# A change to a kernel

A Trainium2 kernel in Tile. Each change is traced through the code before it is run; then its result is given, and at the end why.

## The inputs

From the reference program:

~~~python
D_MODEL = 1024
BATCH = 1
SEQ = 1024
DEPTH = 2
ATTN_HEADS = 8
ATTN_KV_HEADS = 2
ATTN_HEAD_DIM = D_MODEL // ATTN_HEADS
ATTN_WIDTH = ATTN_HEADS * ATTN_HEAD_DIM
ATTN_KV_WIDTH = ATTN_KV_HEADS * ATTN_HEAD_DIM
ATTN_ROT_DIM = ATTN_HEAD_DIM // 4
IDX_HEADS = 8
IDX_DIM = 64
IDX_ROT_DIM = IDX_DIM // 4
INDEX_TOPK = 256
Q_BLOCK = 128
ROPE_THETA = 500000.0
GDN_HEADS = 8
GDN_DK = 128
GDN_DV = 128
GDN_QK_WIDTH = GDN_HEADS * GDN_DK
GDN_WIDTH = GDN_HEADS * GDN_DV
GDN_QKV_WIDTH = 2 * GDN_QK_WIDTH + GDN_WIDTH
CONV_K = 4
CHUNK = 64
N_BRANCH = 2
NORM_EPS = 1e-6
IN_SPLITS = [
    ATTN_WIDTH,
    ATTN_KV_WIDTH,
    ATTN_KV_WIDTH,
    ATTN_WIDTH,
    IDX_HEADS * IDX_DIM,
    IDX_DIM,
    IDX_HEADS,
    GDN_QKV_WIDTH,
    GDN_WIDTH,
    GDN_HEADS,
    GDN_HEADS,
    N_BRANCH * D_MODEL,
]
IN_COLS = sum(IN_SPLITS)
IN_SPLIT_IDX = [sum(IN_SPLITS[:i + 1]) for i in range(len(IN_SPLITS) - 1)]
kernel_name = "hybrid_dsa_gated_deltanet_parallel"
def setup_inputs(seed: int = 0) -> dict:
    key = jax.random.key(seed)
    ks = jax.random.split(key, 12)
    x = jax.random.normal(ks[0], (BATCH, SEQ, D_MODEL), jnp.float32)
    positions = jnp.broadcast_to(jnp.arange(SEQ, dtype=jnp.int32), (BATCH, SEQ))
    norm_gain = 1.0 + 0.02 * jax.random.normal(ks[1], (DEPTH, D_MODEL), jnp.float32)
    w_in = jax.random.normal(ks[2], (DEPTH, D_MODEL, IN_COLS), jnp.float32) * D_MODEL ** -0.5
    conv_w = jax.random.normal(ks[3], (DEPTH, CONV_K, GDN_QKV_WIDTH), jnp.float32) * CONV_K ** -0.5
    a_log = jnp.log(jax.random.uniform(ks[4], (DEPTH, GDN_HEADS), jnp.float32, 1.0, 16.0))
    dt = jnp.exp(jax.random.uniform(ks[5], (DEPTH, GDN_HEADS), jnp.float32,
                                    math.log(1e-3), math.log(1e-1)))
    dt_bias = dt + jnp.log(-jnp.expm1(-dt))
    gdn_norm_gain = 1.0 + 0.02 * jax.random.normal(ks[6], (DEPTH, GDN_DV), jnp.float32)
    idx_k_gain = 1.0 + 0.02 * jax.random.normal(ks[7], (DEPTH, IDX_DIM), jnp.float32)
    w_out = jax.random.normal(ks[8], (DEPTH, D_MODEL, D_MODEL), jnp.float32) * D_MODEL ** -0.5
    final_gain = 1.0 + 0.02 * jax.random.normal(ks[9], (D_MODEL,), jnp.float32)
    return {"x": x, "positions": positions, "norm_gain": norm_gain, "w_in": w_in,
            "conv_w": conv_w, "a_log": a_log, "dt_bias": dt_bias,
            "gdn_norm_gain": gdn_norm_gain, "idx_k_gain": idx_k_gain,
            "w_out": w_out, "final_gain": final_gain}
def setup_inputs(seed=0):
    import zlib
    import numpy as np
    out = dict(_drawn_inputs(seed))
    spreads = {}
    factors = {'norm_gain': 3.334, 'gdn_norm_gain': 6.059, 'idx_k_gain': 8.0, 'final_gain': 2.848}
    for name, (base, spread) in spreads.items():
        noise = np.random.default_rng([zlib.crc32(name.encode()), seed]).standard_normal(out[name].shape)
        drawn = base * np.exp(spread * noise) if base else spread * noise
        out[name] = __import__('jax').numpy.asarray(drawn.astype(out[name].dtype))
    for name, factor in factors.items():
        out[name] = (out[name] * factor).astype(out[name].dtype)
    return out
~~~

## The kernel

This version passes the check below. Parts that the changes do not touch are left out, as marked.

~~~python
import itertools
import math
from contextlib import ExitStack, contextmanager
import numpy as np
import concourse.bass as bass
import concourse.tile as tile
from concourse import mybir
from concourse._compat import with_exitstack
import concourse._compat as _compat
def _warn_once_fixed(msg, *args, **kwargs):
    kwargs.pop("level", None)
_compat.warn_once_per_call_stack = _warn_once_fixed
_compat.log.warn_once_per_call_stack = _warn_once_fixed
try:
    bass.log.warn_once_per_call_stack = _warn_once_fixed
except Exception:
    pass
F32 = mybir.dt.float32
F32R = mybir.dt.float32r
F16 = mybir.dt.float16
BF16 = mybir.dt.bfloat16
I32 = mybir.dt.int32
AF = mybir.ActivationFunctionType
OP = mybir.AluOpType
AX = mybir.AxisListType
PSUM = bass.MemoryType.PSUM
DRAM = bass.MemoryType.DRAM
P = 128
S = 1024
D = 1024
T = S // P
KT = D // P
HEADS = 8
KVH = 2
GROUP = HEADS // KVH
IDXH = 8
IDXD = 64
TOPK = 256
EPS = 1e-6
THETA = 500000.0
C_Q, C_K, C_V, C_ZA, C_IDX, C_QKVB, C_ZB, C_BETA, C_GA, C_GB = (
    0, 1024, 1280, 1536, 2560, 3144, 6216, 7240, 7256, 8280)
IDXW = 600
BIG = 3.0e38
MASKED = -1.0e30
SEL = list(range(TOPK // P, T))
SEL_STAGES = [([5], [4, 3, 2]), ([7], [6])]
SHARE, SCORE_COST, SEL_COST = 2.0, 1.5, 1.4
GATES = (4, 1, 1, 1, 1)
GATED = (0, HEADS - 1, HEADS)
FIRST = 2
LATER = 1
BETWEEN = 4
WARM = 8
LAG = 2
AHEAD, PLANNED, BEHIND = 1000, 2000, -10
AT_DECAYS, AT_EXP, AT_KEYS, AT_QUERIES, AT_PRODUCTS, AT_ROW, AT_DECAYED, AT_VALUES = (
    76, (126, 130, 134, 138), (100, 106), (142, 147), (151, 155, 159, 163), 152, 184, (204, 210))
AT_SECOND, AT_PAIRS, AT_CHUNKS, AT_NORMS, AT_OUTPUTS = 38, 336, 374, 537, (546, 552)
AT_SQUARES, AT_SUMS, AT_ROOTS, AT_GAINS, AT_SCALED = 187, (458, 537), 550, (541, 545), (610, 616)
STEP_PAIRS, STEP_CHUNKS = 6, 7
def instead(stack, then):
    stack.close()
    then()
    yield 0.0
def ap(t, offset, dims):
    return bass.AP(tensor=t.tensor, offset=t.offset + offset, ap=dims)
def interleave(gens):
    gens = list(gens)
    while gens:
        for g in list(gens):
            try:
                yield next(g)
            except StopIteration:
                gens.remove(g)
class Trunk:
    def __init__(self, ctx, tc, args):
# ... lines 78 to 81 left out
        self.const = ctx.enter_context(tc.tile_pool(name="const", bufs=1))
        self.dram = ctx.enter_context(tc.tile_pool(name="scratch", bufs=1, space=DRAM))
        self.small = ctx.enter_context(tc.tile_pool(name="small", bufs=2))
        self.quads = ctx.enter_context(tc.tile_pool(name="edge", bufs=1)).tile([P, 32], F32, name="edge")
        self.act = ctx.enter_context(tc.tile_pool(name="act", bufs=1))
        self.wp = ctx.enter_context(tc.tile_pool(name="bulk", bufs=1))
        self.tags, self.turn = {}, 0
        self.beside, self.credit = None, 0.0
        self.ahead, self.scored = {}, False
        self.plan, self.count, self.act_last = [], 0, None
        ctx.enter_context(self.banks(acc=(1, 2), tr=(1, 2)))
    @contextmanager
    def banks(self, **tags):
        with self.tc.tile_pool(name="psum", bufs=1, space=PSUM) as pool:
            self.tags.update({k: (pool, *v) for k, v in tags.items()})
            yield
            for k in tags:
                del self.tags[k]
    def bank(self, tag):
        if tag == "acc" and "more" in self.tags:
            self.turn = (self.turn + 1) % 3
            tag = "more" if self.turn == 0 else tag
        pool, n, bufs = self.tags[tag]
        return pool.tile([P, 512 * n], F32, name=tag, bufs=bufs)
    def tr(self):
        return self.bank("tr")
    def rsqrt(self, v, n, y=None, rows=P):
        nc = self.nc
        if y is None:
            y = self.small.tile([P, n], F32, name="rs_y")[:rows]
        t = self.small.tile([P, n], F32, name="rs_t")[:rows]
# ... lines 113 to 120 left out
    def split(self, hi, lo, src):
        self.nc.scalar.copy(hi, src)
        self.nc.vector.tensor_sub(lo, src, hi.bitcast(F32))
    def identity(self):
        nc = self.nc
        self.ident = self.const.tile([P, P], F32, name="ident")
        nc.gpsimd.memset(self.ident, 0.0)
        nc.gpsimd.affine_select(self.ident, self.ident, pattern=[[-1, P]], compare_op=OP.not_equal, fill=1.0,
                                base=0, channel_multiplier=1)
    def warm_up(self):
        pt = self.tr()
        for _ in range(WARM):
            self.nc.tensor.matmul(pt, self.ident, self.ident[:, None, :].to_broadcast([P, 4, P]), start=True, stop=True)
    def constants(self, first):
        nc, c = self.nc, self.const
        self.ones = c.tile([P, P], F32, name="ones")
        nc.gpsimd.memset(self.ones, 1.0)
        def tri(name, fill_in, fill_out, cm, step, base, dtype=F32):
            m = c.tile([P, P], dtype, name=name)
            nc.gpsimd.memset(m, fill_in)
            nc.gpsimd.affine_select(m, m, pattern=[[step, P]], compare_op=OP.is_ge, fill=fill_out, base=base,
                                    channel_multiplier=cm)
            return m
        self.tri_in = tri("tri_in", 1.0, 0.0, -1, 1, 0)
        self.tri_out = tri("tri_out", 1.0, 0.0, 1, -1, -1)
        self.tri_mid = c.tile([P, P], F32, name="tri_mid")
# ... lines 147 to 149 left out
        self.causal01 = c.tile([P, 2 * P], BF16, name="causal01")
# ... lines 151 to 153 left out
        self.xinit = c.tile([P, 8, 32], F32, name="xinit")
# ... lines 155 to 165 left out
        for l in range(self.depth):
            rows = first.tile([P, P], F32, name="rows", bufs=2)
# ... lines 168 to 171 left out
            f = c.tile([P, 97], F32, name=f"feat{l}")
# ... lines 173 to 175 left out
            g = c.tile([P, IDXD], F32, name=f"ig{l}")
            nc.sync.dma_start(out=g, in_=ap(self.idx_gain[l], 0, [[0, P], [1, IDXD]]))
            self.ig.append(g)
            al = c.tile([P, 8], F32, name=f"al{l}")
# ... lines 180 to 183 left out
            db = c.tile([P, 8], F32, name=f"db{l}")
            nc.sync.dma_start(out=db, in_=ap(self.dt_bias[l], 0, [[0, P], [1, 8]]))
            self.dtb.append(db)
    def rope_tables(self):
# ... lines 188 to 193 left out
        self.cos = c.tile([P, T, n], F32, name="cos")
        self.sin = c.tile([P, T, n], F32, name="sin")
        with self.tc.tile_pool(name="rope", bufs=1) as w:
            pos_i = w.tile([P, T], I32, name="pos_i")
            nc.sync.dma_start(out=pos_i, in_=self.positions.rearrange("b (t p) -> p (b t)", p=P))
            pos = w.tile([P, T], F32, name="pos")
            nc.vector.tensor_copy(pos, pos_i)
            inv = w.tile([P, n], F32, name="inv")
            for i, f in enumerate(freqs):
                nc.gpsimd.memset(inv[:, i:i + 1], float(f))
            r = w.tile([P, T, n], F32, name="r")
            nc.vector.tensor_mul(r, pos[:, :, None].to_broadcast([P, T, n]), inv[:, None, :].to_broadcast([P, T, n]))
            k = w.tile([P, T, n], F32, name="k")
# ... lines 207 to 214 left out
            t = w.tile([P, T, n], F32, name="t")
# ... lines 216 to 223 left out
    def rope(self, pool, v, tok, which, heads, eng=None):
# ... lines 225 to 231 left out
        a = pool.tile(shape, F32, name="rope_a", bufs=2)
        b = pool.tile(shape, F32, name="rope_b", bufs=2)
# ... lines 234 to 239 left out
    def make_h(self, pool, xs, gain, ht, ts):
        nc = self.nc
        ssq = self.small.tile([P, len(ts)], F32, name="n_ssq", bufs=4)
        for i, t in enumerate(ts):
            junk = pool.tile([P, D], F32, name="sq_junk", bufs=2)
# ... lines 245 to 247 left out
        for i, t in enumerate(ts):
            hn = pool.tile([P, D], F32, name="hn", bufs=2)
# ... lines 250 to 258 left out
    def tick(self, mm):
        if self.beside is None:
            return
        self.credit += SHARE
        with self.tc.issue_after(mm.ins):
            while self.credit > 0 and self.beside is not None:
                cost = next(self.beside, None)
                if cost is None:
                    self.beside, self.credit = None, 0.0
                else:
                    self.credit -= cost
    def at(self, pos, step):
        self.plan.append((pos, len(self.plan), step))
# ... lines 272 to 284 left out
    def w_tiles(self, srcs, n):
        nc, pool = self.nc, self.wp
        raw = pool.tile([P, 512], F32, name="w_raw", bufs=3)
        for o, w, a in srcs:
            dst = raw[:, o:o + w]
            if len(a.shape) == 3:
                dst = dst.rearrange("p (k c) -> p k c", k=a.shape[1])
            nc.sync.dma_start(out=dst, in_=a)
        hi = pool.tile([P, 512], F32R, name="w_hi", bufs=KT)
        lo = pool.tile([P, 512], F32R, name="w_lo", bufs=KT)
        self.split(hi[:, :n], lo[:, :n], raw[:, :n])
        return hi, lo
    def token_weights(self, w, pieces, now=True):
        def tiles():
            for k in range(KT):
                srcs, o = [], 0
                for c0, width in pieces:
                    srcs.append((o, width, w[k * P:(k + 1) * P, c0:c0 + width]))
                    o += width
                yield self.w_tiles(srcs, o)
        ws, gen = [], tiles()
        if now:
            ws.extend(gen)
        return ws, sum(x[1] for x in pieces), gen
    def proj_tokens(self, weights, act, evac, t0=0, tag=lambda t: "acc", then=None, lead=False):
        nc = self.nc
        ws, n, _ = weights
        order = [(t, k) for t in range(t0, T) for k in range(KT)]
        if then:
            order.sort(key=lambda x: (x[0], x[1]) if x[0] < T - 2 else (T - 2, x[1] + LAG * (x[0] == T - 1)))
        if lead:
            order.sort(key=lambda x: (t0, x[1] + LAG * (x[0] > t0)) if x[0] < t0 + 2 else (t0 + 2, 0))
        acc = {}
        for t, k in order:
            if t not in acc:
                acc[t] = self.bank(tag(t))
            ts = slice(t * P, (t + 1) * P)
            for i, (a, b) in enumerate(((act[0], 0), (act[0], 1), (act[1], 0))):
                mm = nc.tensor.matmul(acc[t][:, :n], a[:, k, ts], ws[k][b][:, :n], start=k == 0 and i == 0,
                                      stop=k == KT - 1 and i == 2)
            if then and t == T - 1:
                then[0].append(next(then[2]))
            if k == KT - 1:
                evac(t, acc.pop(t)[:, :n])
            if k % 4 == 3:
                self.tick(mm)
    def feat_weights(self, w, c0):
        return list(self.feat_tiles(w, c0))
    def feat_tiles(self, w, c0):
        for g in range(2):
            src = w[4 * g * P:4 * (g + 1) * P, c0:c0 + P].rearrange("(k p) c -> p k c", p=P)
            yield self.w_tiles([(0, 512, src)], 512)
    def proj_feat(self, ws, half, act, evac, tag="acc"):
        hs = slice(half * 512, half * 512 + 512)
        acc = self.bank(tag if isinstance(tag, str) else next(tag))[:, :512]
        for k in range(KT):
            cs = slice((k % 4) * P, (k % 4 + 1) * P)
            for i, (a, b) in enumerate(((0, 0), (0, 1), (1, 0))):
                mm = self.nc.tensor.matmul(acc, ws[k // 4][a][:, cs], act[b][:, k, hs], start=k == 0 and i == 0,
                                           stop=k == KT - 1 and i == 2)
                self.count += 1
                if not (k == KT - 1 and i == 2):
                    self.planned(mm.ins)
# ... lines 348 to 352 left out
    def token_phase(self, l, ip, ht, first):
# ... lines 354 to 356 left out
        self.ya = dr.tile([HEADS, P, S], F32, name="ya_gate")
        self.qs = dr.tile([S, D], F32, name="qs")
        self.ks = dr.tile([S, 256], F32, name="ks")
        self.vs = dr.tile([S, 256], F32, name="vs")
        self.masks = {t: dr.tile([P, (t + 1) * P], BF16, name=f"mask{t}") for t in SEL}
        raw = ip.tile([P, T, IDXW], F32, name="idx_raw")
        copy = lambda t, a, o: nc.scalar.copy(raw[:, t, o:o + 300], a)
        def evac(t, a, chunk):
            st = ip.tile([P, 512], F32, name="stage", bufs=3)
            nc.scalar.copy(st, a)
            rows = slice(t * P, (t + 1) * P)
            heads = 4 if chunk < 2 else 2
            v = st[:, :heads * P].rearrange("p (o h d) -> p o h d", o=1, d=P)
            self.rope(ip, v, slice(t, t + 1), self.rope_a, heads, nc.gpsimd)
            if chunk < 2:
                nc.gpsimd.dma_start(out=self.qs[rows, chunk * 512:chunk * 512 + 512], in_=st)
            else:
                nc.gpsimd.dma_start(out=self.ks[rows], in_=st[:, :256])
                nc.gpsimd.dma_start(out=self.vs[rows], in_=st[:, 256:])
        qkv = [self.token_weights(w, [(512 * ch, 512)], False) for ch in range(3)]
        second = self.token_weights(w, [(C_IDX, 300)], False)
        self.proj_tokens(first, ht, lambda t, a: copy(t, a, 300), then=second)
        if l == 0:
            with tc.tile_pool(name="rows", bufs=1) as p:
                self.constants(p)
        self.proj_tokens(second, ht, lambda t, a: copy(t, a, 0), SEL[0], then=qkv[0], lead=True)
        with tc.tile_pool(name="decay", bufs=1) as p:
            self.decays(l, p, raw)
        with tc.tile_pool(name="sel", bufs=1) as p, self.banks(wide=(2, 2)), ExitStack() as scoring:
            ps = scoring.enter_context(tc.tile_pool(name="tok", bufs=1))
            scores = {t: p.tile([P, (t + 1) * P], F32, name=f"scores{t}") for t in SEL}
            select = interleave([self.select(p, i, scores, *st) for i, st in enumerate(SEL_STAGES)])
            def signs():
                self.scored = True
                self.sp = scoring.enter_context(tc.tile_pool(name="signs", bufs=1))
            self.beside = itertools.chain(self.index_scores(l, ps, raw, scores), instead(scoring, signs), select)
            turns = itertools.cycle(("acc", "wide"))
            gates = [itertools.chain(*(self.feat_tiles(w, c + f * P) for f in range(2) for c in (C_ZA, C_GA)))]
            gates = [[], None, gates[0]]
            for ch in range(3):
                self.proj_tokens(qkv[ch], ht, lambda t, a: evac(t, a, ch),
                                 tag=lambda t: next(turns) if self.scored else "acc",
                                 then=qkv[ch + 1] if ch < 2 else gates, lead=ch > 0)
            for f in range(2):
# ... lines 401 to 403 left out
            self.scored = False
            for _ in self.beside or ():
                pass
            self.beside = None
    def decays(self, l, p, raw):
        nc = self.nc
        sm = self.small
        shape = [P, T, 8]
        mk = lambda n: sm.tile(shape, F32, name=n, bufs=1)
        self.beta = mk("beta")
        nc.scalar.activation(self.beta, raw[:, :, 584:592], AF.Exp, scale=-1.0)
        nc.vector.tensor_scalar(self.beta, self.beta, 1.0, None, op0=OP.add)
        nc.vector.reciprocal(self.beta, self.beta)
        z, u, w1, d, q = (p.tile(shape, F32, name=f"sp_{i}") for i in range(5))
        nc.vector.tensor_add(z, raw[:, :, 592:600], self.dtb[l][:, None, :].to_broadcast(shape))
        nc.vector.tensor_scalar(u, z, -1.0, None, op0=OP.mult)
        nc.vector.tensor_tensor(u, u, z, op=OP.min)
# ... lines 421 to 423 left out
        nc.scalar.activation(w1, w1, AF.Ln)
        nc.vector.tensor_scalar(q, d, 2.0 ** -24, None, op0=OP.max)
        nc.vector.reciprocal(q, q)
        nc.vector.tensor_mul(q, q, u)
# ... lines 428 to 431 left out
        g = p.tile(shape, F32, name="g")
        nc.vector.scalar_tensor_tensor(g, z, 0.0, w1, op0=OP.max, op1=OP.add)
        nc.vector.tensor_mul(g, g, self.nexpa[l][:, None, :].to_broadcast(shape))
        g2 = g.rearrange("p t h -> p (t h)")
        pt = self.tr()
        for i, m in enumerate((self.tri_in, self.tri_out, self.tri_mid, self.ones)):
            nc.tensor.matmul(pt[:, 64 * i:64 * i + 64], m, g2, start=True, stop=True)
        self.egc, self.egs, self.ngm, self.egt = mk("egc"), mk("egs"), mk("ngm"), mk("egt")
# ... lines 440 to 447 left out
        row = p.tile([64, 2, P], F32, name="row")
        nc.vector.tensor_copy(row[:, 0], pr[:64, :P])
        nc.scalar.activation(row[:, 1], pr[:64, P:2 * P], AF.Exp)
        self.rows = self.dram.tile([2, T, 8, P], F32, name="rows")
        nc.sync.dma_start(out=self.rows.rearrange("a t h c -> (t h) a c"), in_=row)
    def index_scores(self, l, p, raw, scores):
        nc = self.nc
        shape = [P, T, 8]
        wi = self.small.tile(shape, F32, name="w_idx", bufs=1)
        nc.vector.tensor_scalar(wi, raw[:, :, 576:584], IDXH ** -0.5 * IDXD ** -0.5, None, op0=OP.mult)
        kn2 = p.tile([P, T, 2, IDXD], F32, name="relu", bufs=3)
        kn = kn2[:, :, 0]
        sq = p.tile([P, T, IDXD], F32, name="relu", bufs=3)
        kr = raw[:, :, 512:576]
        nc.vector.tensor_mul(sq, kr, kr)
        ssq = self.small.tile([P, T], F32, name="k_ssq")
# ... lines 464 to 471 left out
        kh = p.tile([P, S], F32R, name="k_hi")
        kl = p.tile([P, S], F32R, name="k_lo")
        for half in range(2):
# ... lines 475 to 479 left out
            self.split(kh[:, hs], kl[:, hs], pt)
        t0 = SEL[0]
        q4 = raw[:, t0:, 0:512].rearrange("p t (h d) -> p t h d", d=IDXD)
        self.rope(p, q4, slice(t0, T), self.rope_i, IDXH)
        def queries(t):
            qh, ql = (p.tile([P, IDXH // 2, P], F32R, name=nm, bufs=2) for nm in ("qi_hi", "qi_lo"))
            pt = self.tr()
            for i in range(IDXH // 2):
                nc.tensor.transpose(pt[:, i * P:(i + 1) * P], raw[:, t, i * P:(i + 1) * P], self.ident)
            self.split(*(a.rearrange("p h t -> p (h t)") for a in (qh, ql)), pt)
            return qh, ql
        later = queries(t0)
        yield SCORE_COST
        for t in SEL:
            qh, ql = later
            n = (t + 1) * P
            sc = scores[t]
            parts = [slice(o, min(o + 512, n)) for o in range(0, n, 512)]
            some = 2 if n <= 512 else 1
            for i in range(0, IDXH // 2, some):
                rel = [p.tile([P, some, n], F32, name="relu", bufs=3) for _ in range(2)]
                ps = [self.bank("wide") for _ in range(2)]
                for u in range(some):
                    for cols in parts:
                        o = slice(512 * u + cols.start, 512 * u + cols.stop)
                        for j, (a, b) in enumerate(((qh, kh), (qh, kl), (ql, kh))):
                            for half in range(2):
                                rows = slice(IDXD * half, IDXD * half + IDXD)
                                nc.tensor.matmul(ps[half][:, o], a[rows, i + u], b[rows, cols], start=j == 0,
                                                 stop=j == 2)
                for half in range(2):
                    if some == 2:
                        nc.scalar.activation(rel[half], ps[half].rearrange("p (u c) -> p u c", u=2)[:, :, :n], AF.Relu)
                    else:
                        nc.scalar.activation(rel[half][:, 0], ps[half][:, :n], AF.Relu)
                for u in range(some):
                    for half in range(2):
# ... lines 517 to 523 left out
                if i + some == 2 and t + 1 < T:
                    later = queries(t + 1)
                yield SCORE_COST * 2 * n * some / S
            nc.vector.tensor_tensor(sc[:, n - P:n], sc[:, n - P:n], self.causal_sel, op=OP.min)
    def select(self, p, which, scores, on_dve, on_act):
        nc = self.nc
        blocks, n_dve = on_dve + on_act, len(on_dve)
        nb = len(blocks)
        sc = [scores[t] for t in blocks]
        mk = lambda n, dt=F32: p.tile([P, 4], dt, name=f"{n}{which}")[:, :nb]
        cnt, tau, dec = mk("t_cnt"), mk("t_tau"), mk("t_dec", I32)
        bits, cand, neg, neg1 = mk("t_bits", I32), mk("t_cand", I32), mk("t_neg", I32), mk("t_neg1", I32)
        f = lambda a, i: a[:, i:i + 1].bitcast(F32)
        def count(i, thr, op):
            junk = p.tile([P, S + 32], F16, name="t_junk", bufs=1)
            nc.vector.tensor_scalar(junk[:, :sc[i].shape[1]], sc[i], thr, 0.0, op0=op, op1=OP.add,
                                    accum_out=cnt[:, i:i + 1])
        for i in range(nb):
            count(i, 0.0, OP.is_ge)
            n = sc[i].shape[1]
            nc.vector.memset(tau[:, i:i + 1], float(n - TOPK if i < n_dve else n - 2 * TOPK))
# ... lines 545 to 547 left out
        nc.vector.tensor_scalar(bits, bits, 1 << 30, None, op0=OP.bitwise_or)
        yield SEL_COST
        for b in range(30, -1, -1):
            for i in range(n_dve, nb):
                n = sc[i].shape[1]
                junk = self.sp.tile([P, S], F16, name="t_sign", bufs=6)
                nc.scalar.activation(junk[:, :n], sc[i], AF.Sign, bias=f(bits, i), scale=-1.0,
                                     accum_out=cnt[:, i:i + 1])
            for i in range(n_dve):
                count(i, f(bits, i), OP.is_lt)
            nc.vector.scalar_tensor_tensor(cand, neg1 if b else neg, max(b - 1, 0), bits, op0=OP.logical_shift_left,
                                           op1=OP.bitwise_xor)
            nc.vector.tensor_tensor(dec, cnt, tau, op=OP.is_gt)
            nc.vector.scalar_tensor_tensor(bits, dec, b, cand, op0=OP.logical_shift_left, op1=OP.bitwise_xor)
            yield SEL_COST
        lo, far = mk("t_lo", I32), mk("t_far", I32)
        nc.vector.tensor_scalar(lo, bits, 0xFFFF, None, op0=OP.bitwise_and)
# ... lines 565 to 577 left out
        nc.vector.tensor_tensor(up, bits, step, op=OP.bitwise_xor)
        yield SEL_COST
        nc.vector.memset(cnt[:, :n_dve], 0.0)
        for i in range(n_dve, nb):
            count(i, f(up, i), OP.is_ge)
        nc.vector.tensor_scalar(dec, cnt, float(TOPK), None, op0=OP.is_ge)
        nc.vector.tensor_scalar(dec, dec, -1.0, None, op0=OP.mult)
        nc.vector.tensor_tensor(dec, dec, step, op=OP.bitwise_and)
        nc.vector.tensor_tensor(bits, bits, dec, op=OP.bitwise_xor)
        yield SEL_COST
        eqs, less = mk("t_eqs"), mk("t_less")
        sg = [None] * nb
        def signs(i):
            sg[i] = self.sp.tile([P, S], F16, name="t_sign", bufs=6)[:, :sc[i].shape[1]]
            nc.scalar.activation(sg[i], sc[i], AF.Sign, bias=f(bits, i), scale=-1.0, accum_out=cnt[:, i:i + 1])
        signs(0)
        for i, t in enumerate(blocks):
            n = (t + 1) * P
            if i + 1 < nb:
                signs(i + 1)
            eq = p.tile([P, S], F16, name="t_eq", bufs=1)[:, :n]
            run = p.tile([P, S + 32], F16, name="t_junk", bufs=1)[:, :n]
# ... lines 600 to 604 left out
            nc.vector.tensor_mul(run, run, eq)
            nc.vector.tensor_tensor(run, run, sg[i], op=OP.max)
            msk = scores[t].bitcast(BF16)[:, :n]
            nc.vector.tensor_scalar(msk, run, 0.0, MASKED, op0=OP.is_gt, op1=OP.mult)
            nc.gpsimd.dma_start(out=self.masks[t], in_=msk)
            yield SEL_COST
    def gated(self, l, ht, cz, cg, tag="acc", dst=None):
        nc = self.nc
        w, p = self.w_in[l], self.wp
        ws = self.ahead.pop(cz, None) or [self.feat_weights(w, c) for c in (cz, cg)]
        for half in range(2):
            b = p.tile([P, 512], F32, name="gate", bufs=2) if dst is None else dst[:, 512 * half:512 * half + 512]
            for i in range(2):
                def evac(hs, acc):
                    th = p.tile([P, 512], F32, name="th", bufs=2)
                    self.act_last = nc.scalar.activation(th, acc, AF.Tanh, scale=0.5).ins
                    nc.vector.scalar_tensor_tensor(b, th, 1.0, b if i else acc, op0=OP.add, op1=OP.mult)
                self.proj_feat(ws[i], half, ht, evac, tag)
            yield b
    def gate_a(self, l, ht, f, tag="acc", then=None, dst=None):
        for _ in self.gate_steps(l, ht, f, tag, then, dst):
            pass
    def gate_steps(self, l, ht, f, tag, then=None, dst=None):
        for half, b in enumerate(self.gated(l, ht, C_ZA + f * P, C_GA + f * P, tag, dst)):
            self.stored = self.nc.sync.dma_start(out=self.ya[f, :, 512 * half:512 * half + 512], in_=b).ins
            if half == 0 and then is not None:
                self.ahead[C_ZA + then * P] = [self.feat_weights(self.w_in[l], c + then * P) for c in (C_ZA, C_GA)]
            yield
    def feature_phase(self, l, ht):
        nc, tc = self.nc, self.tc
        self.yb = self.dram.tile([HEADS, P, S], F32, name="yb")
        self.turn = 0
        with tc.tile_pool(name="early", bufs=1) as pe, tc.tile_pool(name="decays", bufs=1) as pd, \
                tc.tile_pool(name="late", bufs=1) as pl, tc.tile_pool(name="keys", bufs=1) as pk, \
                tc.tile_pool(name="feat", bufs=1) as p, self.banks(ch=(1, 2), oc=(1, 1), more=(1, 1)):
            self.pe, self.pd, self.pk = pe, pd, pk
            self.pl = pl
            XF = pl.tile([P, T, 64], F32, name="xf")
            self.xps = [pe.tile([P, S + 4], F32, name=f"xp{i}") for i in range(2)]
# ... lines 644 to 646 left out
            for h in range(HEADS + 1):
# ... lines 648 to 653 left out
                if h in GATED:
                    i = 1 + GATED.index(h)
                    for f in range(sum(GATES[:i]), sum(GATES[:i + 1])):
                        dst = None if h < HEADS else p.tile([P, S], F32, name="kf", bufs=3)
# ... lines 658 to 687 left out
    def zeros(self, a):
        with self.tc.issue_after(self.behind):
            self.nc.vector.memset(a, 0.0)
    def decays_load(self, p, hd):
        nc, h = self.nc, hd["h"]
        E = hd["H"] = self.pd.tile([P, T, P], F32, name="H", bufs=2)
        with self.tc.issue_after((self.stored, self.taken, self.back)[min(h, 2)]):
            nc.sync.dma_start(out=E, in_=ap(self.rows, h * P, [[0, P], [8 * P, T], [1, P]]))
        masked = nc.gpsimd.affine_select(E, E, pattern=[[0, T], [1, P]], compare_op=OP.is_ge, fill=MASKED, base=0,
                                         channel_multiplier=-1)
        qe = hd["qe"] = self.pe.tile([P, S], F32, name="qe", bufs=1)
        queue, prior = (nc.sync, self.back) if h == 1 else (nc.gpsimd, masked.ins)
        with self.tc.issue_after(prior):
            queue.dma_start(out=qe.rearrange("p (t c) -> p t c", c=P),
                            in_=ap(self.rows, (T * 8 + h) * P, [[0, P], [8 * P, T], [1, P]]))
    def decays_exp(self, hd, first):
        for c in (first, first + 1):
            self.nc.scalar.activation(hd["H"][:, c], hd["H"][:, c], AF.Exp, bias=self.ngm[:, c, hd["h"]:hd["h"] + 1])
    def conv(self, l, p, ht, hd, name, base, bufs):
        nc = self.nc
        feat = self.feat[l]
        dst = hd[name] = p.tile([P, S], F32, name=name, bufs=bufs)
# ... lines 710 to 713 left out
        def evac(hs, acc):
            o = hs.start
            nc.scalar.copy(xp[:, 4 + o:516 + o], acc)
            self.act_last = nc.scalar.activation(dst[:, hs], acc, AF.Copy, scale=cw(3)).ins
# ... lines 718 to 729 left out
    def turned(self, src, half):
        pt = self.tr()
        for i in range(4):
            c = 4 * half + i
            self.nc.tensor.transpose(pt[:, i * P:(i + 1) * P], src[:, c * P:(c + 1) * P], self.ident)
        return pt
    def squares(self, pt, ssq):
        junk = self.wp.tile([P, 512], F32, name="th", bufs=2)
        self.nc.scalar.activation(junk, pt, AF.Square)
        self.nc.vector.tensor_reduce(ssq, junk.rearrange("p (c d) -> p c d", c=4), axis=AX.X, op=OP.add)
    def gdn_keys(self, p, hd, half):
        nc, sm = self.nc, self.small
        h = hd["h"]
        if half == 0:
            hd["kdec"] = self.pk.tile([P, T, P], F32, name="kdec", bufs=2)
            hd["ssq"] = sm.tile([P, 16], F32, name="g_ssq")
# ... lines 746 to 750 left out
        if half == 1:
            mk = lambda n: sm.tile([P, T], F32, name=n)
# ... lines 753 to 760 left out
    def gdn_row(self, p, hd):
        nc, sm = self.nc, self.small
        ptc = self.tr()
        nc.tensor.transpose(ptc[:T, :P], hd["nc"], self.ident)
        crow = sm.tile([T, P], F32, name="g_crow")
        nc.scalar.copy(crow, ptc[:T, :P])
        cscr = self.dram.tile([T * 4, 32], F32, name="cscr", bufs=2)
        nc.sync.dma_start(out=cscr.rearrange("(t b) i -> t (b i)", b=4), in_=crow)
        ccomp = hd["ccomp"] = sm.tile([P, 32], F32, name="g_ccomp")
        for q in range(4):
            nc.sync.dma_start(out=ccomp[32 * q:32 * q + 32], in_=cscr)
    def gdn_queries(self, hd, half):
        if hd["flat"]:
            nc, xq = self.nc, hd["xq"][:, 4:]
            if half == 0:
                nc.vector.transpose(xq, hd["qf"])
                nc.scalar.activation(xq, xq, AF.Square)
            return
        self.squares(self.turned(hd["qf"], half), hd["ssq"][:, 8 + 4 * half:12 + 4 * half])
        if half == 1:
            zq = hd["zq"] = self.small.tile([P, T], F32, name="g_zq")
            self.nc.vector.tensor_scalar(zq, hd["ssq"][:, 8:16], 4 * EPS, P * EPS, op0=OP.add, op1=OP.mult)
    def gdn_sums(self, hd, half):
        nc = self.nc
        a, b = (hd[k].rearrange("p c i -> p (c i)")[:, 512 * half:512 * half + 512] for k in ("A", "kdec"))
        if half == 0:
            hd["ro"] = self.pl.tile([P, 32], F32, name="ro", bufs=2)
        ro = hd["ro"]
        nc.vector.transpose(b, a)
        nc.vector.tensor_reduce(ro[:, 16 * half:16 * half + 16], b.rearrange("p (b d) -> p b d", d=32), axis=AX.X,
                                op=OP.add)
        if half == 1:
            nc.vector.scalar_tensor_tensor(ro, hd["rq"], P * P * EPS, ro, op0=OP.mult, op1=OP.add)
    def gdn_roots(self, hd):
        nc = self.nc
        pt = self.tr()[:32, :32]
        nc.tensor.matmul(pt, hd["ro"], self.quads, start=True, stop=True)
        ms = self.pl.tile([P, 32], F32, name="ms", bufs=1)[:32]
        nc.vector.tensor_scalar(ms, pt, 4 * EPS * P * EPS, None, op0=OP.add)
        rs = self.rsqrt(ms, 32, rows=32)
        row = self.dram.tile([32, 32], F32, name="roots", bufs=2)
        nc.gpsimd.dma_start(out=row, in_=rs)
        nc.gpsimd.dma_start(out=hd["vb"].rearrange("p c i -> p (c i)"), in_=ap(row, 0, [[0, P], [1, S]]))
    def gdn_squares(self, hd):
        hd["rq"] = self.pl.tile([P, 32], F32, name="rq", bufs=2)
        self.nc.vector.tensor_reduce(hd["rq"], hd["xq"][:, 4:].rearrange("p (b d) -> p b d", d=32), axis=AX.X, op=OP.add)
    def gdn_products(self, p, hd, c):
        nc = self.nc
        kf, H = hd["kf"], hd["H"]
        if c == 0:
            hd["A"] = self.pl.tile([P, T, P], F32, name="A", bufs=2)
# ... lines 812 to 820 left out
    def gdn_inverse(self, p, hd):
        with self.tc.high_priority(offset=AHEAD - PLANNED):
            self.inverse_blocks(p, hd["H"], hd["ccomp"])
    def gdn_values(self, p, hd, half):
        nc = self.nc
        if half == 0:
            hd["vb"] = self.pl.tile([P, T, P], F32, name="vb", bufs=2)
        pt = self.turned(hd["vv"], half)
        for i in range(4):
            c = 4 * half + i
            nc.scalar.activation(hd["vb"][:, c], pt[:, i * P:(i + 1) * P], AF.Copy, scale=hd["br"][:, c:c + 1])
    def gdn_chunks(self, p, hd):
# ... lines 833 to 836 left out
        osq = None if flat else sm.tile([P, T], F32, name="g_osq")
        hd["osq"] = osq
        st = None
        for c in range(T):
# ... lines 841 to 843 left out
            else:
                pk = self.bank("ch")[:, :P]
                nc.tensor.matmul(pk, kf[:, cs], st, start=True, stop=True)
                r = self.pl.tile([P, P], F32, name="g_r", bufs=2)
# ... lines 848 to 851 left out
            u = self.pl.tile([P, P], F32, name="g_u", bufs=2)
            nc.scalar.copy(u, pu)
            yield
            if c < T - 1:
                pn = self.bank("ch")[:, :P]
                nc.tensor.matmul(pn, kdec[:, c], u, start=True, stop=True)
                new = self.pl.tile([P, P], F32, name="g_s", bufs=2)
# ... lines 859 to 870 left out
            else:
                junk = self.pl.tile([P, P], F32, name="o_junk", bufs=1)
# ... lines 873 to 875 left out
    def gdn_finish(self, l, p, ht, hd):
# ... lines 877 to 879 left out
        def norms():
            o = hd["vb"]
            ms = self.small.tile([P, T], F32, name="g_ms")
            nc.vector.scalar_tensor_tensor(ms, hd["osq"], 1.0 / P, hd["zq"], op0=OP.mult, op1=OP.add)
            rs = self.rsqrt(ms, T)
            nc.vector.tensor_mul(o, o, rs[:, :, None].to_broadcast([P, T, P]))
        def outputs(half):
            h, b = hd["h"], gates[half]
            pt = self.tr()
            for i in range(4):
                nc.tensor.transpose(pt[:, i * P:(i + 1) * P], hd["vb"][:, 4 * half + i], self.ident)
            self.behind = nc.vector.scalar_tensor_tensor(b, pt, feat[:, 96:97], b, op0=OP.mult, op1=OP.mult).ins
            nc.sync.dma_start(out=self.yb[h, :, 512 * half:512 * half + 512], in_=b)
        def flat(name, half):
            return hd[name].rearrange("p c i -> p (c i)")[:, 512 * half:512 * half + 512]
        def gains(half):
            b = gates[half]
            self.behind = nc.vector.scalar_tensor_tensor(b, flat("vb", half), feat[:, 96:97], b, op0=OP.mult,
                                                         op1=OP.mult).ins
        def scaled(half):
            y = flat("vb", half)
            nc.gpsimd.tensor_mul(y, y, gates[half])
            nc.gpsimd.dma_start(out=self.yb[hd["h"], :, 512 * half:512 * half + 512], in_=y)
# ... lines 903 to 911 left out
    def inverse_blocks(self, p, H, ccomp):
        nc = self.nc
        hs = self.dram.tile([T, 4, 32, 32], F32, name="hscr", bufs=2)
# ... lines 915 to 917 left out
        ln = self.pl.tile([P, 32, 32], F32, name="wide", bufs=1)
# ... lines 919 to 921 left out
        X = self.pl.tile([P, 8, 32], F32, name="xc", bufs=1)
        with self.tc.issue_after(scaled.ins):
            nc.vector.tensor_copy(X, self.xinit)
        for j in range(31):
            n = j // 4 + 1
            tmp = self.pl.tile([P, 8, 32], F32, name="xtmp", bufs=1)
# ... lines 928 to 931 left out
        xs = self.dram.tile([T, 4, 32, 32], F32, name="xscr", bufs=2)
# ... lines 933 to 937 left out
    def inverse_pairs(self, p, hd, XF):
        nc, nc_ = self.nc, hd["nc"]
        XT = H = hd["H"]
# ... lines 941 to 947 left out
        y2 = self.pl.tile([P, T, 32], F32, name="y2", bufs=1)
        pairs = [(slice(32 * b, 32 * b + 32), slice(32 * b + 32, 32 * b + 64)) for b in (0, 2)]
        py = self.bank("ch")
# ... lines 951 to 970 left out
        py = self.bank("ch")
# ... lines 972 to 980 left out
    def attention(self, l, ht, src, dst):
        with self.banks(wide=(1, 3), out=(1, 1)):
            with self.tc.tile_pool(name="rowp", bufs=1) as self.rp, self.tc.tile_pool(name="att", bufs=1) as p:
                mx = self.mixture(l, p, ht)
            return mx, self.out_half(l, mx, src, dst)
    def out_half(self, l, mx, src, dst):
        nc = self.nc
        def evac(t, a):
            rows = slice(t * P, (t + 1) * P)
            x = self.wp.tile([P, 512], F32, name="th", bufs=2)
            nc.gpsimd.dma_start(out=x, in_=src[rows, :512])
            self.halved = nc.vector.tensor_add(x, x, a).ins
            nc.gpsimd.dma_start(out=dst[rows, :512], in_=x)
        rest = self.token_weights(self.w_out[l], [(512, 512)], False)
        self.proj_tokens(self.token_weights(self.w_out[l], [(0, 512)]), mx, evac,
                         tag=lambda t: "out" if t < BETWEEN or t % 3 == 1 else "acc", then=rest)
        return rest
    def mixture(self, l, p, ht):
        nc = self.nc
        kt = [p.tile([P, KVH, S], F32R, name=n) for n in ("kt_hi", "kt_lo")]
        vt = [p.tile([P, T, 256], F32R, name=n) for n in ("vt_hi", "vt_lo")]
        def load(a, g):
            r = self.rp.tile([P, T, P], F32, name="pr", bufs=3)
            nc.sync.dma_start(out=r, in_=a[:, g * P:(g + 1) * P].rearrange("(t p) c -> p t c", p=P))
            return r
        def keys(g):
            raw = load(self.ks, g)
            for half in range(2):
                pt = self.tr()
                for i in range(4):
                    nc.tensor.transpose(pt[:, i * P:(i + 1) * P], raw[:, 4 * half + i], self.ident)
                hs = slice(512 * half, 512 * half + 512)
                self.split(kt[0][:, g, hs], kt[1][:, g, hs], pt)
        def vals(g):
            gs = slice(g * P, g * P + P)
            self.split(vt[0][:, :, gs], vt[1][:, :, gs], load(self.vs, g))
# ... lines 1017 to 1022 left out
        for k in range(-3, len(units)):
# ... lines 1024 to 1038 left out
            if k == LATER:
                for _ in gates:
                    pass
                mx = [self.act.tile([P, KT, S], F32R, name=n) for n in ("hi_t", "lo_t")]
# ... lines 1043 to 1046 left out
    def queries(self, p, t, g):
        nc = self.nc
        n = (t + 1) * P
        ts = slice(t * P, (t + 1) * P)
        heads = slice(GROUP * g, GROUP * g + GROUP)
        if g == 0 and t in SEL:
            self.mask[t] = p.tile([P, S], BF16, name="mask", bufs=2)
            nc.sync.dma_start(out=self.mask[t][:, :n], in_=self.masks[t])
        elif g == 0:
            self.mask[t] = self.causal01[:, (1 - t) * P:]
        raw = self.rp.tile([P, GROUP * P], F32, name="qraw", bufs=2)
        nc.sync.dma_start(out=raw, in_=self.qs[ts, 512 * g:512 * g + 512])
        ga, yb = (p.tile([P, GROUP, P], F32, name=nm, bufs=2) for nm in ("ga", "yb_t"))
        nc.sync.dma_start(out=ga, in_=self.ya[heads, :, ts].rearrange("h p t -> p h t"))
        nc.sync.dma_start(out=yb, in_=self.yb[heads, :, ts].rearrange("h p t -> p h t"))
        qt = [p.tile([P, GROUP, P], F32R, name=nm, bufs=2) for nm in ("qt_hi", "qt_lo")]
        pt = self.tr()
        for i in range(GROUP):
            nc.tensor.transpose(pt[:, i * P:(i + 1) * P], raw[:, i * P:(i + 1) * P], self.ident)
        self.split(*(a.rearrange("p h t -> p (h t)") for a in qt), pt)
        return dict(t=t, qt=qt, ga=ga, yb=yb, mask=self.mask[t])
    def probabilities(self, p, q, kt, g, pair):
# ... lines 1069 to 1072 left out
        for i in range(pair, pair + 2):
            nmax = BIG
            row = (p if i > pair else self.rp).tile([P, S], F32, name="ps" if i > pair else "pr", bufs=2 if i > pair else 3)[:, :n]
            e = n if n <= 512 else n // 2
            w = max(e, 256)
            for o in range(0, n, e):
# ... lines 1079 to 1081 left out
                least, nmax = nmax, self.small.tile([P, 1], F32, name="a_nmax", bufs=8)
                nc.vector.tensor_tensor_reduce(row[:, o:o + e], ps[:, :e], mask[:, o:o + e], -scale, least, OP.add,
                                               OP.min, nmax)
            den = self.small.tile([P, 1], F32, name="a_den", bufs=4)
# ... lines 1086 to 1090 left out
    def values(self, p, q, rows, vt, g, pair, mx):
# ... lines 1092 to 1094 left out
        for j0 in range(0, t + 1, 2):
# ... lines 1096 to 1102 left out
            pth = p.tile([P, 512], F32R, name="pt_hi", bufs=2)
            ptl = p.tile([P, 512], F32R, name="pt_lo", bufs=2)
# ... lines 1105 to 1111 left out
        ps = slice(pair, pair + 2)
# ... lines 1113 to 1118 left out
    def run(self):
# ... lines 1120 to 1122 left out
        for l in range(self.depth):
            new = self.dram.tile([S, D], F32, name=f"x{l}")
            with tc.tile_pool(name="idx", bufs=1) as ip:
                with tc.tile_pool(name="io", bufs=1) as p:
                    gain = p.tile([P, D], F32, name="gain")
# ... lines 1128 to 1132 left out
                        def each(t, xs):
                            nc.gpsimd.dma_start(out=src[t * P:(t + 1) * P, 512:], in_=xs[t][:, 512:])
                            self.make_h(p, xs, gain, ht, [t])
                        self.residual(l, p, src, rest, first, each)
                    else:
                        ht = [self.act.tile([P, KT, S], F32R, name=n) for n in ("hi_t", "lo_t")]
# ... lines 1139 to 1147 left out
        with tc.tile_pool(name="io", bufs=1) as p:
            gain = p.tile([P, D], F32, name="gain")
# ... lines 1150 to 1153 left out
    def row(self, a, v):
        self.nc.sync.dma_start(out=a, in_=ap(v, 0, [[0, P], [1, D]]))
    def residual(self, l, p, src, rest, then=None, each=None):
        nc = self.nc
        xs = []
        for t in range(T):
            a = p.tile([P, D], F32, name="x", bufs=T)
# ... lines 1161 to 1172 left out
            def evac(t, a):
                s = xs[t][:, 512:]
                nc.vector.tensor_add(s, s, a)
                if each:
                    each(t, xs)
            self.proj_tokens(rest[1], rest[0], evac, then=then, lead=True)
        return xs
    def finish(self, p, xs, gain):
# ... lines 1181 to 1183 left out
        ahead = p.tile([P, 512], F32, name="ahead")
        nc.vector.tensor_mul(ahead, xs[T - 1][:, halves[0]], gain[:, halves[0]])
        for t in range(T):
            ssq = [self.small.tile([P, 1], F32, name=f"f_ssq{i}", bufs=4) for i in range(2)]
            for a, hs in zip(ssq, halves):
                junk = p.tile([P, 512], F32, name="sq_junk", bufs=2)
# ... lines 1190 to 1193 left out
            y = p.tile([P, D], F32, name="hn", bufs=2)
# ... lines 1195 to 1203 left out
def kernel_body(ctx, tc, *args):
    Trunk(ctx, tc, args).run()
_INS = ["x", "positions", "norm_gain", "w_in", "conv_w", "a_log", "dt_bias", "gdn_norm_gain", "idx_k_gain",
        "w_out", "final_gain"]
_OUTS = [((1, S, D), "float32")]
def kernel(**inputs):
# ... lines 1210 to 1213 left out
    for name in _INS:
        a = np.ascontiguousarray(inputs[name])
        arrays[f"in_{name}_dram"] = a
        args.append(nc.dram_tensor(f"in_{name}_dram", a.shape, mybir.dt.from_np(a.dtype), kind="ExternalInput").ap())
    for i, (shape, dtype) in enumerate(_OUTS):
        args.append(nc.dram_tensor(f"out_{i}_dram", shape, mybir.dt.from_np(np.dtype(dtype)),
# ... lines 1220 to 1225 left out
~~~

## The check

Each version is built for the chip and then run in the instruction-level simulator with its race detector on. The run must end, and the outputs must be finite and agree with the reference within bounds. A version can fail by a data race, a semaphore race, a deadlock, NaN or inf, wrong values, a read of memory that it has not written, or a refusal by the build. The simulator fills memory that was never written with NaN and refuses most reads of bytes that still belong to an earlier tile. Tile gives a tile its slot at its first write; tiles of one tag take their slots in the order in which the code first writes them, while other ready work may be reordered; a deadlock over slots is found when the kernel is built. The race detector takes semaphore waits and drains, with what follows from them, as order. Queue order serves between TensorE's matmuls and transposes, except in the row-tile case below; on another engine it does not order a compute instruction's write after an earlier compute instruction's read, whatever the distance. It also counts as data races, when nothing orders them, two engines on one PSUM bank and 32-partition quadrant, reads included; two matmuls from different row tiles of one tiling mode into one bank and quadrant; and two Pool instructions in which different Q7 cores both read or both write the same 16 partitions, the cores being counted from each operand's start partition. A wait on an engine's compute instruction covers its earlier compute instructions. Most reads of SBUF or PSUM bytes last written under another tensor's name are refused, padding included.

## Change 1, to the kernel above

~~~diff
--- before.py
+++ after.py
@@ -88,7 +88,7 @@
         self.tags, self.turn = {}, 0
         self.beside, self.credit = None, 0.0
         self.ahead, self.scored = {}, False
-        self.plan, self.count, self.act_last = [], 0, None
+        self.plan, self.count, self.act_last, self.block = [], 0, None, 0
         ctx.enter_context(self.banks(acc=(1, 2), tr=(1, 2)))
     @contextmanager
     def banks(self, **tags):
@@ -385,11 +385,12 @@
         with tc.tile_pool(name="sel", bufs=1) as p, self.banks(wide=(2, 2)), ExitStack() as scoring:
             ps = scoring.enter_context(tc.tile_pool(name="tok", bufs=1))
             scores = {t: p.tile([P, (t + 1) * P], F32, name=f"scores{t}") for t in SEL}
-            select = interleave([self.select(p, i, scores, *st) for i, st in enumerate(SEL_STAGES)])
+            streams = [self.select(p, i, scores, *st) for i, st in enumerate(SEL_STAGES)]
             def signs():
                 self.scored = True
                 self.sp = scoring.enter_context(tc.tile_pool(name="signs", bufs=1))
-            self.beside = itertools.chain(self.index_scores(l, ps, raw, scores), instead(scoring, signs), select)
+            self.beside = itertools.chain(self.early(self.index_scores(l, ps, raw, scores), streams[0]),
+                                          instead(scoring, signs), interleave(streams))
             turns = itertools.cycle(("acc", "wide"))
             gates = [itertools.chain(*(self.feat_tiles(w, c + f * P) for f in range(2) for c in (C_ZA, C_GA)))]
             gates = [[], None, gates[0]]
@@ -492,6 +493,7 @@
         yield SCORE_COST
         for t in SEL:
             qh, ql = later
+            self.block = t
             n = (t + 1) * P
             sc = scores[t]
             parts = [slice(o, min(o + 512, n)) for o in range(0, n, 512)]
@@ -525,6 +527,12 @@
                     later = queries(t + 1)
                 yield SCORE_COST * 2 * n * some / S
             nc.vector.tensor_tensor(sc[:, n - P:n], sc[:, n - P:n], self.causal_sel, op=OP.min)
+    def early(self, scoring, stream):
+        for cost in scoring:
+            yield cost
+            if self.block > max(sum(SEL_STAGES[0], [])):
+                next(stream)
+                yield 0.0
     def select(self, p, which, scores, on_dve, on_act):
         nc = self.nc
         blocks, n_dve = on_dve + on_act, len(on_dve)
@@ -550,7 +558,8 @@
         for b in range(30, -1, -1):
             for i in range(n_dve, nb):
                 n = sc[i].shape[1]
-                junk = self.sp.tile([P, S], F16, name="t_sign", bufs=6)
+                junk = self.sp.tile([P, S], F16, name="t_sign", bufs=6) if which else \
+                    p.tile([P, 5 * P], F16, name="t_first", bufs=1)
                 nc.scalar.activation(junk[:, :n], sc[i], AF.Sign, bias=f(bits, i), scale=-1.0,
                                      accum_out=cnt[:, i:i + 1])
             for i in range(n_dve):
~~~

### Trace

1. The hunks in order.
 - Hunk 1: `__init__` adds a Python attribute `self.block = 0`. It touches no memory.
 - Hunk 2: `token_phase` keeps the two `select` generators in `streams`. It wraps `index_scores` and `streams[0]` in `self.early(...)`, and later interleaves both streams.
 - Hunk 3: `index_scores` sets `self.block = t` at the head of each block.
 - Hunk 4: the new generator `early` advances `streams[0]` once per score yield while `self.block > 5`.
 - Hunk 5: in the bit loop, stream 0 writes its sign junk to `p.tile([P, 5 * P], F16, name="t_first", bufs=1)` (1280 bytes per partition, pool "sel") instead of `t_sign` in `self.sp`.

2. Hunk 5, shape. Stream 0 is `([5], [4, 3, 2])`, so its `range(n_dve, nb)` covers blocks 4, 3 and 2, with n = 640, 512 and 384. `junk[:, :n]` fits in 640 columns. The output is an SBUF F16 tile written by ScalarE, as `t_sign` was, and the accumulator still goes to `cnt`. Legal.

3. Hunk 5, slots. `t_first` has one slot and only ScalarE writes it; nothing reads it. Each new tile waits for the release of the last, which depends on that tile's single activation. That activation needs only `bits`, `cnt` and its scores, none of which waits on a later `t_first`. No ring of waits forms here.

4. Hunk 5, space. Growth is 1280 bytes while "tok" is open. Printed parts per partition: act 65536, bulk 47104, "idx" raw and stage 25344, scores 33 * 512 = 16896, `t_junk` 2112, `t_eq` 2048, and in "tok" relu 12288, keys 8192, queries 8192. That is 187712 against roughly 208 KiB (212992). The constants, the rope temporaries and part of `small` have left-out lines, so the exact total cannot be formed. The visible margin is 25280 bytes before those, and nothing printed shows that 1280 more cannot fit.

5. Hunk 2, `self.sp`. Could stream 0 use `self.sp` before `signs()` creates it, or a closed one from layer 0? Before the bit loop only `count` runs, with junk in `p`. Inside the loop, `which` is 0 and so `t_first` is chosen. The remaining use is the inner `signs(i)` after all 31 bits. How far `early` gets is counted next.

6. Layer 0 run by hand. `self.block` starts at 0.
 - First trip: `index_scores` emits the keys and `queries(2)` and reaches `yield SCORE_COST`, which stands before `for t in SEL:`. `early` passes the cost on; on resumption 0 > 5 is false.
 - Blocks 2 and 3: n = 384 and 512, `some` = 2, two yields each. Blocks 4 and 5: four yields each. The test stays false throughout.
 - Resuming after the last yield of block 5 emits the `causal_sel` minimum on block 5, then sets `self.block = 6`. The first yield of block 6 follows.
 - From there blocks 6 and 7 give 4 + 4 yields, so 8 calls of `next(stream)`: one up to the first `yield SEL_COST`, then bits 30 to 24.
 Stream 0 is far from exhausted, so `next` raises no StopIteration, and `self.sp` is not reached. Scores 2 to 5, causal minimum included, have all been written in program order before the first `count`. Layer 0 is sound here.

7. Hunk 2, the change of phase. After `early` ends, `instead(scoring, signs)` closes "tok" and opens "signs"; then `interleave(streams)` resumes stream 0 at bit 23 and starts stream 1. Stream 0's small tiles carry the suffix 0 and lie in "sel", which stays open. The shared `t_junk` is written by VectorE in code order and Tile tracks it. Closes.

8. Hunk 4, engines. The advanced steps put VectorE counts and ScalarE signs beside the scoring work on SBUF tiles. They touch no PSUM bank and no Pool instruction, so no bank or Q7 pairing is added.

9. Layer 1: what does `self.block` hold on entry? The printed writes are `self.block` set to 0 in `__init__` and `self.block = t` in the loop. `tile_trunk_kernel` builds one `Trunk(ctx, tc, args)`, and `run` loops `for l in range(self.depth)` on that object; the inputs set DEPTH = 2. Layer 0 leaves `self.block = 7`. `token_phase` as changed assigns `streams` and `self.beside` but does not reset it.

10. First trip in layer 1. `index_scores` again reaches the `yield SCORE_COST` ahead of the loop, so `self.block = t` has not run in this layer. On resumption `early` tests 7 > 5, which is true, and calls `next(stream)`. Stream 0 starts with
 `for i in range(nb): count(i, 0.0, OP.is_ge)`
 and `count` reads `sc[i]`, the tiles `scores[5]`, `[4]`, `[3]`, `[2]`.

11. Who has written those bytes? In layer 1 `scores` is a fresh dict of `p.tile(...)` from a freshly opened "sel" pool. The code that fills `sc` sits inside `for t in SEL:`, past this yield, and the layer's first block has not begun. Could scheduling place the reads after the writes? Dependencies follow program order: a read traced before a write gets that write placed behind it. So the count precedes every score write in layer 1, on any schedule.

12. What the read meets. Tile gives a slot at the first write, and these tiles have had none, so their bytes are NaN from the fill or belong to an earlier tile. The initial counts also decide whether the starting bits make sense, yet they are taken only once; a later block 6 resumes in the bit loop and does not repeat them. So even without a refusal the result would be spoiled.

13. Weighing. Hunk 5 and the layer 0 schedule hold. The stale `self.block` is met on every schedule in layer 1 and is first felt as VectorE reading never-written `scores` tiles. A build-time complaint about a tile read with no slot is a lesser possibility, as is NaN or a wrong selection further on. The forecast is a read of memory not written.

Verdict before the run: it reads memory that it has not written, or goes out of bounds (chance of passing: 4 in 100).

### Result

The version read memory that it had not written, or went out of bounds.

~~~text
RuntimeError: Attempt to read data for sbuf tensor scores5_14893 (id: 2347) accessed memory that's potentially conflicting with
  - x_13798 (line 1169, id: 2211)
  - x_13819 (line 1169, id: 2218)
~~~

## Trying a fix

Steps 9 to 12 found this: `self.block` enters layer 1 as 7. The refused read is of `scores5_14893`; line 1169 is `residual`'s tile `x`, old owner of those bytes. The marker must restart per layer, best in `index_scores`, before its first yield.

~~~diff
--- before.py
+++ after.py
@@ -455,4 +455,5 @@
         nc = self.nc
         shape = [P, T, 8]
+        self.block = 0
         wi = self.small.tile(shape, F32, name="w_idx", bufs=1)
         nc.vector.tensor_scalar(wi, raw[:, :, 576:584], IDXH ** -0.5 * IDXD ** -0.5, None, op0=OP.mult)
~~~

At the first yield of each layer `early` now tests 0 > 5, so `count` waits until blocks 2 to 5 are traced. Layer 1 then makes the same 8 early steps as layer 0, ending with bit 24, before `self.sp` is needed. No tile or byte is added. The failed version already built, so space looks safe; a layer 1 race or slot wait that only the corrected order brings out is the remaining risk. Chance of passing: 90 in 100.

The patched version passed the check.

The run confirms that restarting the marker in each layer removes the refused read, and the check found no second fault behind it; the patched version was not run on a chip. The patch cures the fault and keeps all eight early steps in both layers. It gives up only the one too-early step of layer 1, which had no written scores to read: the next trip set `self.block` to 2, so the stale value let through a single call. No hunk was run alone, so none is proven by itself.

## Why change 1 failed

The deciding rule is that a read traced before a write keeps that place, so a tile's writer has to be traced first; the check's description adds that most reads of bytes still belonging to an earlier tile are refused. Before the change `itertools.chain` started `select` only once `index_scores` had ended, whatever the layer.

A chip could be harmed too (not run): by the code, the opening counts would be taken over leftover bytes and never taken again, so the selection could start from wrong bits; the lines that form those bits are left out.

The trace in hindsight. The forecast before the first run was right, and steps 9 to 11 decided it. Recounted: the first-phase calls in layer 0 are 4 + 4 = 8, one to the first `yield SEL_COST` and seven for bits 30 to 24; the printed space parts sum to 187712, leaving about 25,100 of about 208 KiB. The result settles step 12's alternative in favour of bytes that belonged to an earlier tile, not the NaN fill, and shows that the build accepted the read. Step 4 rested on left-out lines for its total; the kernel was built, so the `t_first` tile found space. The patched version passed with the early steps in both layers, which bears out steps 6 and 7 on the layer 0 schedule and the change of phase.

To carry over. When a generator's progress is gated by an attribute on an object that outlives the layer loop, check its value on entry to each later layer, at the first yield before the assignment that refreshes it.
